# One trunk layer: gated convolution, banded attention and a SiLU FFN

A Trainium2 kernel in raw Bass, and a series of changes to it. Each change is traced through the code, then its result is given.

The kernel processes 1024 tokens of width 1024 as separate engine programs ordered only by hand-written semaphores. Each token tile is normalised on DVE, transposed on PE by `transpose_h` into PSUM, then split by ACT (`high_hT`) and DVE (`low_hT`) into a high and a low part in `hT`; weights are split the same way, and each product of two split operands is three matmuls. PSUM is used as four pairs `PP[0]` to `PP[3]` of two 512-column banks, and `banks_for_h` says which banks a transposed tile borrows. PE starts the input projections with `first_pair`, loops over the head pairs, does the output projection, and opens the FFN with `first_tiles` between the second set of transposes. `hT_psum`, `hT_hi` and `hT_done` count transposed, high-split and low-split tiles, and PE waits on `hT_done` before it reuses a bank that held such a tile.

## The inputs

The reference program's inputs, by name, type and shape:

~~~text
x: float32 [1, 1024, 1024]
w_in: float32 [1, 1024, 3072]
w_conv: float32 [1, 512, 3]
rel_bias: float32 [1, 8, 257]
g_conv_out: float32 [1, 512]
g_attn_out: float32 [1, 512]
w_out: float32 [1, 1024, 1024]
g_pre_mix: float32 [1, 1024]
g_post_mix: float32 [1, 1024]
g_pre_ffn: float32 [1, 1024]
g_post_ffn: float32 [1, 1024]
w_ffn_in: float32 [1, 1024, 5632]
w_ffn_out: float32 [1, 2816, 1024]
~~~

## The kernel

This version passes the check below. Parts that the changes do not touch are left out, as marked.

~~~python
from contextlib import ExitStack, contextmanager
import concourse.bass as bass
from concourse import mybir
F32 = mybir.dt.float32
F32R = mybir.dt.float32r
I32 = mybir.dt.int32
ALU = mybir.AluOpType
ACT = mybir.ActivationFunctionType
P = 128
EPS = 1e-6
NEG = -1e30
class Chain:
    def __init__(self, engine, sem):
        self.engine, self.sem, self.count, self.base = engine, sem, 0, 0
    def __call__(self, instruction):
        instruction.then_inc(self.sem, 1)
        self.count += 1
        self.engine.wait_ge(self.sem, self.base + self.count)
    @contextmanager
    def loop(self, i, rounds, per_round):
        before = self.count
        self.base = i * per_round
        yield
        assert self.count - before == per_round, (self.count - before, per_round)
        self.base = 0
        self.count = before + rounds * per_round
# ... lines 27 to 39 left out
def trunk_layer(nc, x, w_in, w_conv, rel_bias, g_conv_out, g_attn_out, w_out, g_pre_mix, g_post_mix,
                g_pre_ffn, g_post_ffn, w_ffn_in, w_ffn_out, out):
    _, SEQ, D = x.shape
    _, CONV, TAPS = w_conv.shape
    _, HEADS, REL = rel_bias.shape
    ATTN = g_attn_out.shape[1]
    FF = w_ffn_out.shape[1]
    HD = ATTN // HEADS
    CLIP = (REL - 1) // 2
    CHUNK = 64
    LEFT = 8 * CHUNK
    NT = SEQ // P
    KT = D // P
    PAIRS = HEADS // 2
    UNITS = 2 * NT
    BAND = LEFT + P
    STEPS = UNITS + 2
    HALF = SEQ // 2
    NF = FF // P
    assert CONV // P == PAIRS and NT == 8 and KT == 8 and HD == 64 and D == SEQ == 1024 and NF == 22
    OUT0 = 6 * PAIRS
    PASSES = [(0, 1, 2), (3, 4, 5), (6, 7)]
    ROWS = [0, 1, 2, 4, 5, 6, 7, 3]
    FIN0 = OUT0 + len(PASSES) * KT
    FOUT0 = FIN0 + 2 * NF
    NOUT = len(PASSES) * KT
# ... lines 66 to 70 left out
    x2_d = nc.dram_tensor("x2_scratch", [SEQ, D], F32, kind="Internal").ap()
    ERW = BAND + P - 1
    ext_d = nc.dram_tensor("bias_scratch", [HEADS, ERW], F32, kind="Internal").ap()
    ctx = ExitStack()
    with ctx:
        def sb(name, shape, dt=F32):
            return ctx.enter_context(nc.sbuf_tensor(name, shape, dt))
        def sem(name):
            return ctx.enter_context(nc.semaphore(name))
        hT = sb("hT", [P, 2, KT, SEQ], F32R)
        ws = sb("ws", [P, 4, 2, D], F32R)
        raw = sb("raw", [P, 2, D])
        arena = sb("arena", [P, NF * SEQ])
        misc = sb("misc", [P, 4 * BAND])
        ident = sb("ident", [P, P])
        group = sb("group", [P, 2])
        params = sb("params", [P, PAIRS, 5])
# ... lines 88 to 106 left out
        psum = ctx.enter_context(nc.psum_tensor("psum", [P, 4 * 1024], F32))
        PP = [psum[:, n * 1024:(n + 1) * 1024] for n in range(4)]
        def row(n, width=SEQ, at=0):
            return arena[:, n * SEQ + at:n * SEQ + at + width]
        yT = 0
        BIAS = 8
        QN, KN, VN, Q, K, V = 13, 14, 15, 16, 17, 18
        CV, CU, CR = 19, 20, 21
        cu = row(CU, SEQ + TAPS - 1)
        bias = arena[:, BIAS * SEQ:BIAS * SEQ + HEADS * BAND]
        s_sb = [misc[:, n * BAND:(n + 1) * BAND] for n in range(2)]
        pT = [misc[:, (2 + n) * BAND:(3 + n) * BAND] for n in range(2)]
        turned = misc[:, :].rearrange("p (h b) -> p h b", b=BAND)
        ext = row(CR, ERW)[0:HEADS, :]
        relb = row(CU, REL)[0:HEADS, :]
        JUNK = CV
        GPRE = VN
        YS, XS, GPM, GPF, H_O = (8, 9, 10), (11, 12, 17, 18), 13, 14, (15, 16)
        sil = [misc[:, n * SEQ:(n + 1) * SEQ] for n in range(2)]
        a3 = arena[:, :].rearrange("p (f s) -> p f s", s=SEQ)
        x2t = [a3[:, 2 * n:2 * n + 2, 0:HALF] for n in range(4)]
        yt = [a3[:, 8 + 2 * n:10 + 2 * n, 0:HALF] for n in range(4)]
        hflat = hT[:, :, :, :].rearrange("p a k s -> p (a k s)")
        def banks_for_h(n):
            if n < NT:
                return {5: (1536, 1024), 7: (2560, 1024)}.get(n, (1024 * (n % 3), 512) if n < 4 else (0, 512))
            return {0: (2048, 512), 1: (2048, 512), 2: (2048, 512), 3: (0, 512), 4: (1024, 512),
                    5: (512, 1024), 6: (2560, 1024), 7: (512, 1024)}[n - NT]
        def h_psum(n, half):
            at, step = banks_for_h(n)
            return psum[:, at + half * step:at + half * step + 512]
        def h_parts(part, n):
            at, step = banks_for_h(n)
            to = hT[:, part, :, n % NT * P:(n % NT + 1) * P]
            if step == 512:
                return [(psum[:, at:at + 1024].rearrange("p (k s) -> p k s", s=P), to)]
            return [(h_psum(n, half).rearrange("p (k s) -> p k s", s=P), to[:, 4 * half:4 * half + 4, :])
                    for half in range(2)]
        def split_ahead(c):
            if c < 2 * KT:
                return [c + 1]
            return [c + 1, c + 2] if c == 2 * KT else [c + 2] if c + 2 < NOUT else []
        def ffn_slot(g):
            return (2, 0, 1, 3)[g % 4]
        def mix_slot(c):
            return c % (4 if c // KT == 2 else 2)
        def a_slot(a, width, phase):
            if phase == "mix" and width <= 256:
                return tuple(ws[:, 3, a // 2, at:at + width] for at in (a % 2 * 512, a % 2 * 512 + 256))
            if phase == "mix":
                both = ws[:, 3, a, :]
            else:
                both = hflat[:, a * 1024:(a + 1) * 1024]
            return both[:, 0:width], both[:, 512:512 + width]
        x_landed = [sem(f"x_landed{n}") for n in range(NT)]
        gpre_landed = sem("gpre_landed")
# ... lines 163 to 178 left out
        hT_hi = sem("hT_hi")
        hT_done = sem("hT_done")
        proj_free = sem("proj_free")
        vT_psum = sem("vT_psum")
# ... lines 183 to 231 left out
        def keys(u):
            i = u // 2
            first = max(0, i - LEFT // P)
            return first, (i - first + 1) * P
        CONV_AT = 13
        @block.sync
        def _(sp):
            def load(slot, src):
                sp.dma_start(raw[:, slot, :].rearrange("p (k n) -> p k n", k=KT) if len(src.shape) == 3
                             else raw[:, slot, :], src).then_inc(raw_landed[slot], 16)
            def free(g):
                sp.wait_ge(w_split, g - 1)
            def col(w, at):
                return w[:, :, bass.ds(at, P)]
            def load_x(i):
                sp.dma_start(row(XS[i % 4]), x_d[i * P:(i + 1) * P, :]).then_inc(xr_landed[i % 4], 16)
            X_AFTER = {16: 4, 18: 5, 19: 6, 23: 7}
# ... lines 249 to 296 left out
        def _(pool):
            pool.dma_start(relb, rel_bias[0]).then_inc(rel_landed, 16)
            with nc.allow_non_contiguous_dma("a few small parameters"):
# ... lines 300 to 303 left out
                pool.dma_start(params[:, :, 4:5], g_attn_out[0].rearrange("(t p o) -> p t o", p=P, o=1)
                               ).then_inc(const_landed, 16)
            nc.gpsimd.memset(ident[:, :], 0.0).then_inc(consts_made, 1)
            pool.wait_ge(consts_made, 1)
            nc.gpsimd.affine_select(out=ident[:, :], in_=ident[:, :], compare_op=ALU.not_equal, fill=1.0,
# ... lines 309 to 325 left out
            def factors_to(y, v, n, done, value):
                rsqrt_steps(nc.gpsimd, chain, y, v, newt_pool[:, 0, 0:n], newt_pool[:, 1, 0:n],
                            lambda last: last.then_inc(done, 1))
                pool.wait_ge(done, value)
            def x_factors(first, end, value):
                pool.wait_ge(x_sq, end)
                v = crs[:, first:end]
                chain(nc.gpsimd.tensor_scalar(v, ssq[:, first:end], 1.0 / D, EPS, ALU.mult, ALU.add))
                factors_to(xrs[:, first:end], v, end - first, x_rs, value)
            x_factors(2, 4, 1)
            pool.wait_ge(ext_stored, 16)
# ... lines 337 to 352 left out
            def conv_norm_factors(t):
                pool.wait_ge(conv_var, t + 1)
                factors_to(crs[:, :], var[:, :], 16, conv_factors, t + 1)
            def o_norm_factors(t):
                pool.wait_ge(o_var, t + 1)
                factors_to(rst[:, :], o_eps[:, :], UNITS, o_rs, t + 1)
# ... lines 359 to 363 left out
            def norm_factor(i, sums, factors, done):
                chain(nc.gpsimd.tensor_scalar(var_pool[:, :], sums[:, i:i + 1], 1.0 / D, EPS, ALU.mult, ALU.add))
                factors_to(factors[:, i:i + 1], var_pool[:, :], 1, done, i + 1)
            def y_factor(i):
                pool.wait_ge(y_sq, i + 1)
                norm_factor(i, ssq[:, 8:16], yrs, y_rs)
            def x2_factor(i):
                pool.wait_ge(x2_sq, i + 1)
                norm_factor(i, ssq[:, 16:24], x2rs, x2_rs)
# ... lines 373 to 380 left out
            for hf in range(2):
                for n in range(4):
                    i = 4 * hf + n
                    if hf == 0:
                        pool.wait_ge(a_split, NOUT + NF)
                    else:
                        pool.wait_ge(out_ready, i - 3)
                    pool.dma_start(x2t[n], x2_d[i * P:(i + 1) * P, :].rearrange("p (a b) -> p a b", a=2)
                                   ).then_inc(x2_landed[n], 16)
                for n in range(4 if hf == 0 else 0):
                    i = 4 * hf + n
                    pool.wait_ge(out_ready, i + 1)
                    pool.dma_start(out_d[i * P:(i + 1) * P, :].rearrange("p (a b) -> p a b", a=2), yt[n]
                                   ).then_inc(out_stored[n], 16)
            for n in range(4):
                pool.wait_ge(out_stored[n], 16)
        @block.tensor
        def _(pe):
            mm = nc.tensor.matmul
            tr = nc.tensor.transpose
            def transpose_h(n, src):
                pe.wait_ge(h_ready, n + 1)
                for k in range(KT):
                    to = h_psum(n, k // 4)[:, k % 4 * P:(k % 4 + 1) * P]
                    last = tr(to, row(src)[:, k * P:(k + 1) * P], ident[:, :])
                last.then_inc(hT_psum, 1)
            def project(slot, k, pair, columns=((0, HALF), (HALF, SEQ)), signal=True):
                w = [ws[:, slot, part, k * P:(k + 1) * P] for part in range(2)]
                for wp, hp in ((0, 0), (0, 1), (1, 0)):
                    for at, end in columns:
                        last = mm(PP[pair][:, at:end], w[wp], hT[:, hp, k, at:end],
                                  start=(k == 0 and (wp, hp) == (0, 0)), stop=(k == KT - 1 and wp == 1))
                if k == KT - 1 and signal:
                    last.then_inc(chunk_used, 1)
                return last
            def scores(u):
                h, (first, n) = u % 2, keys(u)
                pair = PP[u % 3]
                for at in range(0, n, 512):
                    w = min(512, n - at)
                    last = mm(pair[:, at:at + w], row(Q, P, (u // 2) * P)[h * HD:(h + 1) * HD, :],
                              row(K, w, first * P + at)[h * HD:(h + 1) * HD, :], start=True, stop=True)
                last.then_inc(scores_psum, 1)
            def transpose_p(u):
                _, n = keys(u)
                for j in range(n // P):
                    last = tr(PP[u % 3][:, j * P:(j + 1) * P], s_sb[u % 2][:, j * P:(j + 1) * P], ident[:, :])
                last.then_inc(pT_psum, 1)
            def times_v(u):
                h, (first, n) = u % 2, keys(u)
                for j in range(n // P):
                    last = mm(PP[u % 3][:, 640:640 + HD], pT[u % 2][:, j * P:(j + 1) * P],
                              row(V, HD, (first + j) * P + h * HD), start=(j == 0), stop=(j == n // P - 1))
                last.then_inc(o_psum, 1)
            def step(t, s, groups, conv_at, post):
                mine = list(groups)
                def fill(n):
                    for _ in range(min(n, len(mine))):
                        f, k = mine.pop(0)
                        if k == 0:
                            pe.wait_ge(w_split, t * 6 + 4 + f)
                            pe.wait_ge(proj_free, t * 6 + 3 + f)
                        project((3 + f) % 2, k, 3)
                if s == 0:
                    pe.wait_ge(qk_ready, t * 2 + 2)
# ... lines 446 to 450 left out
                if s == 0:
                    fill(1)
                    pe.wait_ge(proj_free, t * 6 + 3)
                    for i in range(NT):
                        last = tr(PP[2][:, i * P:(i + 1) * P], row(VN, P, i * P), ident[:, :])
                    last.then_inc(vT_psum, 1)
                if s == 1:
                    fill(1 if post else 2)
                elif len(mine) > 1 or s >= UNITS:
                    fill(2 if len(mine) == 2 and mine[-1][1] == KT - 1 else 1)
                if s >= 2:
                    pe.wait_ge(pT_act, t * UNITS + s - 1)
# ... lines 463 to 479 left out
                if 2 <= s <= UNITS:
                    pe.wait_ge(exp_done, t * UNITS + s)
                    transpose_p(s - 1)
                if post and s == 1:
                    pe.wait_ge(oT_read, t)
            def transpose_o(t, pair):
                pe.wait_ge(o_ready, t)
                for i in range(NT):
                    last = tr(PP[pair][:, i * P:(i + 1) * P], row(CR, P, i * P), ident[:, :])
                last.then_inc(oT_psum, 1)
            def conv_stats(bank):
                for i in range(NT):
                    last = mm(bank[:, 2 * i:2 * i + 2], row(CU, P, i * P), group[:, :], start=True, stop=True)
                return last
            def conv_norms(bank, first, n):
                for b in range(n):
                    last = tr(bank[:, b * P:(b + 1) * P], row(CR, P, (first + b) * P), ident[:, :])
                return last
            def first_pair(f, at, end):
                if at == 0:
                    pe.wait_ge(w_split, f + 1)
                for k in range(KT):
                    project((2, 3, 0)[f], k, (3, 2, 1)[f], ((at, end),), end == SEQ)
            def keep_warm(n):
                for _ in range(n):
                    tr(PP[3][:, HALF:HALF + P], ident[:, :], ident[:, :])
            pe.wait_ge(consts_made, 5)
            for n in range(4):
                keep_warm((20, 0, 0, 0)[n])
                if n == 3:
                    pe.wait_ge(hT_done, 1)
                transpose_h(n, n)
            keep_warm(25)
            pe.wait_ge(hT_done, 4)
            first_pair(0, 0, HALF)
            transpose_h(4, 4)
            transpose_h(5, 5)
            first_pair(1, 0, HALF)
            pe.wait_ge(hT_done, 6)
            transpose_h(6, 6)
            transpose_h(7, 7)
            first_pair(2, 0, HALF)
            pe.wait_ge(hT_done, NT)
            for f in range(3):
                first_pair(f, HALF, SEQ)
            full = [[(s // 3, k) for k in range(8) if k // 3 == s % 3] for s in range(STEPS)]
            late = full[0:3] + [[(1, 0), (1, 1)]] + [[(1, k)] for k in range(2, 8)] + [[(2, k)] for k in range(8)]
            for s in range(2):
                step(0, s, full[s], None, False)
            with pe.Fori(0, PAIRS - 1) as t:
                for s in range(2, STEPS):
                    step(t, s, full[s], CONV_AT, False)
                for s in range(2):
                    step(t + 1, s, full[s], None, True)
            for s in range(2, STEPS):
                step(PAIRS - 1, s, late[s], None, False)
            def out_pair(i):
                return i % 4 if i < 6 else i - 4
            def down(slot, a, tiles, pairs, width, phase, first, last_k, done, signal=True):
                hi, lo = a_slot(a, width, phase)
                for n, tile in enumerate(tiles):
                    pair = PP[pairs[n]]
                    if first:
                        first(n)
                    for part, (ap, wp) in enumerate(((hi, 0), (hi, 1), (lo, 0))):
                        for half in range(2):
                            last = mm(pair[:, half * 512:(half + 1) * 512], ap[:, tile * P:(tile + 1) * P],
                                      ws[:, slot, wp, half * 512:(half + 1) * 512],
                                      start=(first is not None and part == 0), stop=(last_k and part == 2))
                    if last_k and n < len(tiles) - 1:
                        last.then_inc(done, 1)
                if signal:
                    last.then_inc(chunk_used, 1)
                return last
            pe.wait_ge(unit_free, PAIRS * UNITS + 1)
            before = {13: 0, 14: 1, 15: 2, 22: 3, 23: 4}
            for c in range(len(PASSES) * KT):
                p, m = c // KT, c % KT
                tiles = PASSES[p]
                if c in before:
                    i = before[c]
                    pe.wait_ge(y_copied, 3 if i < 3 else 6)
                    if i in (1, 2):
                        pe.wait_ge(hT_done, NT + i)
                    transpose_h(NT + i, H_O[i % 2])
                if c == 2:
# ... lines 566 to 569 left out
                    pe.wait_ge(conv_sq, PAIRS)
                    conv_stats(PP[3]).then_inc(conv_stat, 1)
                if c == 6:
                    pe.wait_ge(conv_rs, PAIRS)
                    conv_norms(PP[3], 0, NT).then_inc(conv_norm, 1)
                pe.wait_ge(w_split, OUT0 + c + 1)
                pe.wait_ge(a_split, c + 1)
                def begin(n, p=p):
                    if p == 1 and n == 0:
                        pe.wait_ge(mix_done, 1)
                    if p == 1 and n >= 1:
                        pe.wait_ge(y_copied, n)
                    if p == 2 and n == 0:
                        pe.wait_ge(hT_done, NT + 3)
                    if p == 2 and n == 1:
                        pe.wait_ge(y_copied, 4)
                down((c + 2) % 3, mix_slot(c), range(len(tiles)), [out_pair(i) for i in tiles], len(tiles) * P, "mix",
                     begin if m == 0 else None, m == KT - 1, y_psum)
            def first_tiles(c, at, end):
                if at == 0:
                    pe.wait_ge(w_split, FIN0 + c + 1)
                for k in range(KT):
                    project(ffn_slot(c), k, c, ((at, end),), end == SEQ)
            pe.wait_ge(hT_done, NT + 4)
            first_tiles(0, 0, HALF)
            pe.wait_ge(hT_done, NT + 5)
            transpose_h(NT + 5, H_O[1])
            first_tiles(1, 0, HALF)
            pe.wait_ge(y_copied, NT)
            first_tiles(2, 0, HALF)
            transpose_h(NT + 6, H_O[0])
            first_tiles(3, 0, HALF)
            pe.wait_ge(hT_done, NT + 6)
            transpose_h(NT + 7, H_O[1])
            pe.wait_ge(hT_done, NT + 7)
            first_tiles(2, HALF, 6 * P)
            pe.wait_ge(hT_done, 2 * NT)
            for c in range(4):
                first_tiles(c, 6 * P if c == 2 else HALF, SEQ)
            def ffn_in(j, par, last=False):
                pe.wait_ge(act_done, j - 1)
                for gu in range(2):
                    pe.wait_ge(w_split, j * 2 + FIN0 + gu + 1)
                    for k in range(KT):
                        done = project(ffn_slot(2 * par + gu), k, 2 * par + gu)
                        if last and gu == 1 and k < 4:
                            done.then_inc(hT_free, 1)
            with pe.Fori(1, NF // 2 - 1) as jj:
                for par in range(2):
                    ffn_in(jj * 2 + par, par)
            ffn_in(NF - 2, 0)
            ffn_in(NF - 1, 1, True)
            def ffn_out(g, c, hf, first, last_k):
                pe.wait_ge(w_split, g + 1)
                pe.wait_ge(a_split, g - FOUT0 + NOUT + 1)
                def begin(n):
                    if hf == 0:
                        pe.wait_ge(act_done, NF - 1 if n < 2 else NF)
                    else:
                        pe.wait_ge(f_copied, n + 1)
                down(ffn_slot(c), c % 4, range(4), range(4), 512, "ffn", begin if first else None, last_k, f_psum)
            for c in range(4):
                ffn_out(FOUT0 + c, c, 0, c == 0, False)
# ... lines 633 to 641 left out
            for n in range(4):
                for c in range(40, 44):
                    if n == 0:
                        pe.wait_ge(w_split, FOUT0 + c + 1)
                        pe.wait_ge(a_split, NOUT + c + 1)
                    last = down(ffn_slot(c), c % 4, (n,), (n,), 512, "ffn", None, c == 43, f_psum, False)
                last.then_inc(f_psum, 1)
        @block.scalar
        def _(act):
            go = nc.scalar.activation
            def high(g, slot, raw_slot, wait_used):
                act.wait_ge(raw_landed[raw_slot], (g // 2) * 16 + 16 if isinstance(g, int) else g)
                if wait_used is not None:
                    act.wait_ge(chunk_used, wait_used)
                go(ws[:, slot, 0, :], raw[:, raw_slot, :], ACT.Copy).then_inc(w_hi, 1)
            def high_r(landed, slot, raw_slot, wait_used):
                act.wait_ge(raw_landed[raw_slot], landed)
                act.wait_ge(chunk_used, wait_used)
                go(ws[:, slot, 0, :], raw[:, raw_slot, :], ACT.Copy).then_inc(w_hi, 1)
            last_junk = []
            def square(src, dst, acc, done):
                if last_junk:
                    act.wait_ge(*last_junk[-1])
                go(dst, src, ACT.Square, accum_out=acc).then_inc(done[0], 1)
                last_junk.append(done)
            def high_hT(n):
                act.wait_ge(hT_psum, n + 1)
                for src, dst in h_parts(0, n):
                    last = go(dst, src, ACT.Copy)
                last.then_inc(hT_hi, 1)
            def sq_x(n):
                act.wait_ge(x_landed[n], 16)
                square(row(n), row(JUNK), ssq[:, n:n + 1], (x_sq, n + 1))
            for n in range(4):
                sq_x(n)
            high_hT(0), high_hT(1), sq_x(4), high_hT(2), sq_x(5), high_hT(3)
            high(0, 2, 0, None)
            sq_x(6), sq_x(7)
            high(1, 3, 1, None)
            high_hT(4), high_hT(5)
            high(2, 0, 0, None)
            high_hT(6), high_hT(7)
            high(3, 1, 1, None)
            act.wait_ge(bias_landed, 32)
            for h in range(4):
                go(bias[:, (4 + h) * BAND:(5 + h) * BAND], turned[:, h, ::-1], ACT.Copy).then_inc(bias_turned, 1)
            scale = HD ** -0.5
            act.wait_ge(chunk_used, 1)
            go(row(Q), PP[3], ACT.Copy, scale=scale).then_inc(proj_free, 1)
            act.wait_ge(proj_free, 2)
            act.wait_ge(chunk_used, 3)
            go(row(VN), PP[1], ACT.Copy).then_inc(proj_free, 1)
            def step(t, s, evac, splits, more):
                if s < UNITS:
                    act.wait_ge(biased, t * UNITS + s + 1)
                    _, n = keys(s)
# ... lines 698 to 732 left out
            def spread_conv(t):
                act.wait_ge(conv_factors, t + 1)
                go(row(CR).rearrange("p (g d) -> p g d", d=HD),
                   crs[:, :].rearrange("p (g o) -> p g o", o=1).broadcast_to([P, 16, HD]), ACT.Copy
                   ).then_inc(conv_rs, 1)
            def square_conv(t, chunks):
                act.wait_ge(proj_free, t * 6 + 3 + chunks)
                go(row(CU), row(CV), ACT.Square).then_inc(conv_sq, 1)
# ... lines 741 to 743 left out
            with act.Fori(0, PAIRS - 1) as t:
                for s in range(2, STEPS):
                    step(t, s, evac, splits, True)
                for s in range(2):
                    step(t + 1, s, evac, splits, False)
            def split_out(c):
                split_out_w(c)
                split_out_a(c)
            def split_out_w(c):
                g = OUT0 + c
                act.wait_ge(raw_landed[g % 2], (g // 2) * 16 + 16)
                act.wait_ge(chunk_used, g - 2)
                go(ws[:, (c + 2) % 3, 0, :], raw[:, g % 2, :], ACT.Copy).then_inc(w_hi, 1)
            def split_out_a(c):
                tiles = PASSES[c // KT]
                width = len(tiles) * P
                if c >= 2:
                    last = c - 2 if c <= 2 * KT else max(c - 4, 2 * KT - 2 + (c - 2 * KT) // 2)
                    act.wait_ge(chunk_used, OUT0 + last + 1)
                if c == 6:
                    act.wait_ge(oT_read, PAIRS)
                if c == 7:
                    act.wait_ge(mix_done, 1)
                hi, _ = a_slot(mix_slot(c), width, "mix")
                go(hi, row(yT + ROWS[c % KT], width, tiles[0] * P), ACT.Copy).then_inc(a_hi, 1)
# ... lines 769 to 775 left out
            def copy_y(i):
                done, value = {0: (y_psum, 1), 1: (y_psum, 2), 2: (chunk_used, OUT0 + KT),
                               3: (y_psum, 3), 4: (y_psum, 4), 5: (chunk_used, OUT0 + 2 * KT),
                               6: (y_psum, 5), 7: (chunk_used, OUT0 + 3 * KT)}[i]
                act.wait_ge(done, value)
                if i >= 3:
                    act.wait_ge(x2_ready, i - 2)
                pair = i % 4 if i < 6 else i - 4
                go(row(YS[i % 3]), PP[pair], ACT.Copy).then_inc(y_copied, 1)
            def sq_y(i):
                act.wait_ge(y_copied, i + 1)
                square(row(YS[i % 3]), row(JUNK), ssq[:, 8 + i:9 + i], (y_sq, i + 1))
            def sq_x2(i):
                act.wait_ge(x2_ready, i + 1)
                act.dma_start(x2_d[i * P:(i + 1) * P, :], row(XS[i % 4])).then_inc(x2_stored[i % 4], 16)
                square(row(XS[i % 4]), row(JUNK), ssq[:, 16 + i:17 + i], (x2_sq, i + 1))
# ... lines 792 to 811 left out
            sq_x2(7), high_hT(NT + 6), high_hT(NT + 7)
            def ffn_in(j, landed, par, more=True):
                act.wait_ge(chunk_used, j * 2 + FIN0 + 1)
                if not isinstance(j, int) or j >= 2:
                    act.wait_ge(act_done, j - 1)
                go(sil[par], PP[2 * par], ACT.Silu).then_inc(silu_done, 1)
                if more:
                    for gu in range(2):
                        high_r(landed, ffn_slot(2 * par + gu), gu, j * 2 + FIN0 + 1 + gu)
            for j in range(2):
                ffn_in(j, (FIN0 // 2 + j + 2) * 16 + 16, j)
# ... lines 823 to 826 left out
            ffn_in(NF - 1, None, 1, False)
            def ffn_high(g, landed, c, hf, f, with_w=True):
                if isinstance(g, int) and g < FOUT0 + 4:
                    act.wait_ge(hT_free, c + 1)
                else:
                    act.wait_ge(chunk_used, g - 3)
                hi, _ = a_slot(c % 4, 512, "ffn")
                go(hi, arena[:, bass.ds(f * SEQ + hf * HALF, HALF)], ACT.Copy).then_inc(a_hi, 1)
                if with_w:
                    high_r(landed, ffn_slot(c + 2), c % 2, g - 1)
            def copy_f(n):
                act.wait_ge(*((f_psum, n + 1) if n < 3 else (chunk_used, FOUT0 + NF)))
                go(yt[n], PP[n].rearrange("p (a b) -> p a b", a=2), ACT.Copy).then_inc(f_copied, 1)
            def sq_f(i):
                if i < 4:
                    act.wait_ge(f_copied, i + 1)
                    square(yt[i], junk3, ssq[:, 24 + i:25 + i], (f_sq, i + 1))
                else:
                    act.wait_ge(f_psum, i)
                    square(PP[i - 4], sil[1], ssq[:, 24 + i:25 + i], (f_sq, i + 1))
            junk3 = sil[1].rearrange("p (a b) -> p a b", a=2)
            def landed_of(c):
                return ((FOUT0 + 2 + c) // 2) * 16 + 16
            for c in range(4):
                ffn_high(FOUT0 + c, landed_of(c), c, 0, c)
# ... lines 852 to 869 left out
        def _(dve):
            chain = Chain(dve, dve_seq)
            ts, tt, stt = nc.vector.tensor_scalar, nc.vector.tensor_tensor, nc.vector.scalar_tensor_tensor
            def rsqrt(dst, v, n):
                y, a = dst, newt[:, 0:n]
                chain(ts(y.bitcast(I32), v.bitcast(I32), -0.5, float(0x5F3759DF), ALU.mult, ALU.add))
                for _ in range(3):
                    chain(tt(a, y, y, ALU.mult))
                    chain(stt(a, a, -0.5, v, ALU.mult, ALU.mult))
                    chain(stt(y, a, 1.5, y, ALU.add, ALU.mult))
            def low(n_hi, slot, raw_slot):
                dve.wait_ge(w_hi, n_hi)
                tt(ws[:, slot, 1, :], raw[:, raw_slot, :], ws[:, slot, 0, :].bitcast(F32),
                   ALU.subtract).then_inc(w_split, 1)
            def low_hT(n):
                dve.wait_ge(hT_hi, n + 1)
                for (src, dst), (_, hi) in zip(h_parts(1, n), h_parts(0, n)):
                    last = tt(dst, src, hi.bitcast(F32), ALU.subtract)
                last.then_inc(hT_done, 1)
            dve.wait_ge(gpre_landed, 16)
            def norm_x(n):
                if n >= 2:
                    dve.wait_ge(x_rs, n // 2)
                stt(row(n), row(n), xrs[:, n:n + 1], row(GPRE), ALU.mult, ALU.mult).then_inc(h_ready, 1)
            dve.wait_ge(x_sq, 2)
            chain(ts(var[:, 0:2], ssq[:, 0:2], 1.0 / D, EPS, ALU.mult, ALU.add))
            rsqrt(xrs[:, 0:2], var[:, 0:2], 2)
            norm_x(0), norm_x(1), low_hT(0), norm_x(2), low_hT(1), norm_x(3), low_hT(2), low_hT(3)
            low(1, 2, 0)
            norm_x(4), norm_x(5)
            low(2, 3, 1)
            norm_x(6), norm_x(7), low_hT(4), low_hT(5)
            low(3, 0, 0)
            low_hT(6), low_hT(7)
            low(4, 1, 1)
            dve.wait_ge(hT_done, NT)
            dve.wait_ge(const_landed, 48)
            nc.vector.memset(gate[:, :], 0.0).then_inc(unit_free, 1)
            dve.wait_ge(proj_free, 1)
            dve.wait_ge(chunk_used, 2)
            nc.vector.tensor_copy(row(K), PP[2]).then_inc(proj_free, 1)
            dve.wait_ge(proj_free, 2)
            nc.vector.memset(nmax[:, :], 0.0).then_inc(qk_ready, 2)
            dve.wait_ge(bias_ready, 2)
            def step(t, s, evac, taps, splits, conv_at, more, post):
                if s == 0 and post:
                    chain(stt(o_eps[:, :], lsum[:, :], EPS, lsum[:, :], ALU.mult, ALU.mult))
                if s == 2:
# ... lines 918 to 941 left out
                if s >= 2:
# ... lines 943 to 947 left out
                    if conv_at and s in (conv_at + 2, conv_at + 3):
                        at = 512 * (s - conv_at - 2)
                        chain(stt(arena[:, bass.ds(t * SEQ + at, 512)], bank[:, 0:512], cur[:, 3:4],
                                  row(CV, 512, at), ALU.mult, ALU.mult))
                    nc.vector.tensor_copy(o_raw[:, u // 2, (u % 2) * HD:(u % 2 + 1) * HD],
                                          bank[:, 640:640 + HD]).then_inc(unit_free, 1)
                if s in evac and t is not last_pair:
                    read_chunk(t, evac[s])
                if s in taps:
                    n = taps.index(s)
                    if n == 0:
                        chain(ts(row(CV), cu[:, 0:SEQ], cur[:, 0:1], None, ALU.mult))
                    else:
                        chain(stt(row(CV), cu[:, n:n + SEQ], cur[:, n:n + 1], row(CV), ALU.mult, ALU.add))
                if t is last_pair:
                    if s in splits:
# ... lines 964 to 986 left out
            def split_in(t, f):
                g = 3 + f
                low(t * 6 + g + 1, g % 2, g % 2)
            def read_chunk(t, f):
                dve.wait_ge(chunk_used, t * 6 + 4 + f)
                if f == 1:
                    nc.vector.memset(cu[:, 0:TAPS - 1], 0.0)
                    tt(cu[:, TAPS - 1:TAPS - 1 + SEQ], PP[3], row(CV), ALU.mult).then_inc(proj_free, 1)
                    dve.wait_ge(proj_free, t * 6 + 3 + 2)
                else:
                    conv_out(t, f + 1)
            def conv_out(t, chunks):
                tt(row(CV), PP[3], row(CV), ALU.mult).then_inc(proj_free, 1)
                dve.wait_ge(proj_free, t * 6 + 3 + chunks)
            def o_norm(t):
                dve.wait_ge(o_sq, t * UNITS)
                tt(o_eps[:, :], o_eps[:, :], osq[:, :], ALU.add).then_inc(o_var, 1)
            def o_scale(t):
                dve.wait_ge(o_rs, t)
                if not isinstance(t, int):
                    dve.wait_ge(conv_rs, t)
                    dve.wait_ge(o_psum, t * UNITS)
                tt(row(CR).rearrange("p (u d) -> p u d", d=HD),
                   o_raw[:, :, :].rearrange("p i (h d) -> p (i h) d", h=2),
                   rst[:, :].rearrange("p (u o) -> p u o", o=1).broadcast_to([P, UNITS, HD]),
                   ALU.mult).then_inc(o_ready, 1)
                dve.wait_ge(o_ready, t)
            def o_finish(t, pair):
                dve.wait_ge(oT_psum, t)
                ts(arena[:, bass.ds((t + PAIRS - 1) * SEQ, SEQ)], pair, cur[:, 4:5], None, ALU.mult
                   ).then_inc(oT_read, 1)
                dve.wait_ge(oT_read, t)
            last_pair = PAIRS - 1
            def split_out(c):
                g = OUT0 + c
                low(g + 1, (c + 2) % 3, g % 2)
                split_out_a(c)
            def split_out_a(c):
                tiles = PASSES[c // KT]
                width = len(tiles) * P
                hi, lo = a_slot(mix_slot(c), width, "mix")
                dve.wait_ge(a_hi, c + 1)
                tt(lo, row(yT + ROWS[c % KT], width, tiles[0] * P), hi.bitcast(F32), ALU.subtract
                   ).then_inc(a_split, 1)
# ... lines 1031 to 1044 left out
            def norm_y(i):
                dve.wait_ge(y_rs, i + 1)
                y, xs = row(YS[i % 3]), row(XS[i % 4])
                chain(stt(y, y, yrs[:, i:i + 1], row(GPM), ALU.mult, ALU.mult))
                dve.wait_ge(xr_landed[i % 4], 16 * (i // 4) + 16)
                tt(xs, y, xs, ALU.add).then_inc(x2_ready, 1)
            def norm_x2(i):
                dve.wait_ge(x2_rs, i + 1)
                if i >= 2:
                    dve.wait_ge(hT_psum, NT + i - 1)
                stt(row(H_O[i % 2]), row(XS[i % 4]), x2rs[:, i:i + 1], row(GPF), ALU.mult, ALU.mult
                    ).then_inc(h_ready, 1)
            def conv_last_stats(_):
                dve.wait_ge(conv_stat, 1)
                ts(var[:, :], PP[3][:, 0:16], 1.0 / HD, EPS, ALU.mult, ALU.add).then_inc(conv_var, 1)
            def conv_last(_):
                dve.wait_ge(conv_norm, 1)
                stt(row(PAIRS - 1), PP[3], cur[:, 3:4], row(CV), ALU.mult, ALU.mult).then_inc(mix_done, 1)
                dve.wait_ge(mix_done, 1)
            def attn_last(_):
                o_finish(PAIRS, PP[3])
# ... lines 1066 to 1089 left out
            for n in range(4):
                dve.wait_ge(x2_stored[n], 16 * (NT // 4))
            def ffn_in(j, par, more=True):
                if more:
                    low(j * 2 + FIN0 + 5, ffn_slot(2 * par), 0)
                dve.wait_ge(silu_done, j + 1)
                dve.wait_ge(chunk_used, j * 2 + FIN0 + 2)
                tt(arena[:, bass.ds(j * SEQ, SEQ)], sil[par], PP[2 * par + 1], ALU.mult).then_inc(act_done, 1)
                if more:
                    low(j * 2 + FIN0 + 6, ffn_slot(2 * par + 1), 1)
# ... lines 1100 to 1104 left out
            ffn_in(NF - 2, 0)
            def ffn_low(g, c, hf, f, with_w=True):
                hi, lo = a_slot(c % 4, 512, "ffn")
                dve.wait_ge(a_hi, g - FOUT0 + NOUT + 1)
                tt(lo, arena[:, bass.ds(f * SEQ + hf * HALF, HALF)], hi.bitcast(F32), ALU.subtract
                   ).then_inc(a_split, 1)
                if with_w:
                    low(g + 3, ffn_slot(c + 2), c % 2)
            def norm_f(i):
                n, hf = i % 4, i // 4
                dve.wait_ge(f_sq, i + 1)
                chain(ts(var[:, 0:1], ssq[:, 24 + i:25 + i], 1.0 / D, EPS, ALU.mult, ALU.add))
                rsqrt(rst[:, 0:1], var[:, 0:1], 1)
                if hf:
                    dve.wait_ge(out_stored[n], 16)
                y = PP[n].rearrange("p (a b) -> p a b", a=2) if hf else yt[n]
                chain(stt(yt[n], y, rst[:, 0:1], sil[0].rearrange("p (a b) -> p a b", a=2), ALU.mult, ALU.mult))
                dve.wait_ge(x2_landed[n], 16 * hf + 16)
                tt(yt[n], yt[n], x2t[n], ALU.add).then_inc(out_ready, 1)
# ... lines 1124 to 1147 left out
_INS = ["x", "w_in", "w_conv", "rel_bias", "g_conv_out", "g_attn_out", "w_out", "g_pre_mix", "g_post_mix",
        "g_pre_ffn", "g_post_ffn", "w_ffn_in", "w_ffn_out"]
def kernel(**inputs):
# ... lines 1151 to 1155 left out
    for name in _INS:
        a = np.ascontiguousarray(inputs[name])
        arrays[f"in_{name}"] = a
        args.append(nc.dram_tensor(f"in_{name}", a.shape, mybir.dt.from_np(a.dtype), kind="ExternalInput").ap())
    out = nc.dram_tensor("out_0", inputs["x"].shape, F32, kind="ExternalOutput").ap()
# ... lines 1161 to 1163 left out
~~~

## The check

Each version is built for the chip and then run in the instruction-level simulator with its race detector on. The run must end, and the outputs must be finite and agree with the reference within bounds. A version can fail by a data race (a PSUM bank conflict among them), a semaphore race, a deadlock, NaN or inf, wrong values, a read of memory that it has not written, or a refusal by the build. The simulator fills memory that was never written with NaN and refuses most reads of bytes that still belong to an earlier tile.

## Change 1, to the kernel above

~~~diff
--- before.py
+++ after.py
@@ -129,7 +129,7 @@
         hflat = hT[:, :, :, :].rearrange("p a k s -> p (a k s)")
         def banks_for_h(n):
             if n < NT:
-                return {5: (1536, 1024), 7: (2560, 1024)}.get(n, (1024 * (n % 3), 512) if n < 4 else (0, 512))
+                return {5: (1536, 1024), 7: (2560, 1024)}.get(n, (1024 * (n % 4), 512) if n < 4 else (0, 512))
             return {0: (2048, 512), 1: (2048, 512), 2: (2048, 512), 3: (0, 512), 4: (1024, 512),
                     5: (512, 1024), 6: (2560, 1024), 7: (512, 1024)}[n - NT]
         def h_psum(n, half):
@@ -404,11 +404,12 @@
                     to = h_psum(n, k // 4)[:, k % 4 * P:(k % 4 + 1) * P]
                     last = tr(to, row(src)[:, k * P:(k + 1) * P], ident[:, :])
                 last.then_inc(hT_psum, 1)
-            def project(slot, k, pair, columns=((0, HALF), (HALF, SEQ)), signal=True):
+            def project(slot, k, pair, halves=(0, 1), signal=True):
                 w = [ws[:, slot, part, k * P:(k + 1) * P] for part in range(2)]
                 for wp, hp in ((0, 0), (0, 1), (1, 0)):
-                    for at, end in columns:
-                        last = mm(PP[pair][:, at:end], w[wp], hT[:, hp, k, at:end],
+                    for half in halves:
+                        last = mm(PP[pair][:, half * HALF:(half + 1) * HALF], w[wp],
+                                  hT[:, hp, k, half * HALF:(half + 1) * HALF],
                                   start=(k == 0 and (wp, hp) == (0, 0)), stop=(k == KT - 1 and wp == 1))
                 if k == KT - 1 and signal:
                     last.then_inc(chunk_used, 1)
@@ -495,33 +496,26 @@
                 for b in range(n):
                     last = tr(bank[:, b * P:(b + 1) * P], row(CR, P, (first + b) * P), ident[:, :])
                 return last
-            def first_pair(f, at, end):
-                if at == 0:
+            def first_pair(f, half):
+                if half == 0:
                     pe.wait_ge(w_split, f + 1)
                 for k in range(KT):
-                    project((2, 3, 0)[f], k, (3, 2, 1)[f], ((at, end),), end == SEQ)
-            def keep_warm(n):
-                for _ in range(n):
-                    tr(PP[3][:, HALF:HALF + P], ident[:, :], ident[:, :])
+                    project((2, 3, 0)[f], k, (3, 2, 1)[f], (half,), half == 1)
             pe.wait_ge(consts_made, 5)
             for n in range(4):
-                keep_warm((20, 0, 0, 0)[n])
-                if n == 3:
-                    pe.wait_ge(hT_done, 1)
                 transpose_h(n, n)
-            keep_warm(25)
             pe.wait_ge(hT_done, 4)
-            first_pair(0, 0, HALF)
+            first_pair(0, 0)
             transpose_h(4, 4)
             transpose_h(5, 5)
-            first_pair(1, 0, HALF)
+            first_pair(1, 0)
             pe.wait_ge(hT_done, 6)
             transpose_h(6, 6)
             transpose_h(7, 7)
-            first_pair(2, 0, HALF)
+            first_pair(2, 0)
             pe.wait_ge(hT_done, NT)
             for f in range(3):
-                first_pair(f, HALF, SEQ)
+                first_pair(f, 1)
             full = [[(s // 3, k) for k in range(8) if k // 3 == s % 3] for s in range(STEPS)]
             late = full[0:3] + [[(1, 0), (1, 1)]] + [[(1, k)] for k in range(2, 8)] + [[(2, k)] for k in range(8)]
             for s in range(2):
@@ -585,27 +579,25 @@
                         pe.wait_ge(y_copied, 4)
                 down((c + 2) % 3, mix_slot(c), range(len(tiles)), [out_pair(i) for i in tiles], len(tiles) * P, "mix",
                      begin if m == 0 else None, m == KT - 1, y_psum)
-            def first_tiles(c, at, end):
-                if at == 0:
+            def first_tiles(c, half):
+                if half == 0:
                     pe.wait_ge(w_split, FIN0 + c + 1)
                 for k in range(KT):
-                    project(ffn_slot(c), k, c, ((at, end),), end == SEQ)
+                    project(ffn_slot(c), k, c, (half,), half == 1)
             pe.wait_ge(hT_done, NT + 4)
-            first_tiles(0, 0, HALF)
+            first_tiles(0, 0)
             pe.wait_ge(hT_done, NT + 5)
             transpose_h(NT + 5, H_O[1])
-            first_tiles(1, 0, HALF)
+            first_tiles(1, 0)
             pe.wait_ge(y_copied, NT)
-            first_tiles(2, 0, HALF)
+            first_tiles(2, 0)
             transpose_h(NT + 6, H_O[0])
-            first_tiles(3, 0, HALF)
+            first_tiles(3, 0)
             pe.wait_ge(hT_done, NT + 6)
             transpose_h(NT + 7, H_O[1])
-            pe.wait_ge(hT_done, NT + 7)
-            first_tiles(2, HALF, 6 * P)
             pe.wait_ge(hT_done, 2 * NT)
             for c in range(4):
-                first_tiles(c, 6 * P if c == 2 else HALF, SEQ)
+                first_tiles(c, 1)
             def ffn_in(j, par, last=False):
                 pe.wait_ge(act_done, j - 1)
                 for gu in range(2):
~~~

The change moves the fourth early transpose to PP[3], removes keep_warm with the hT_done wait inside that loop, and makes project, first_pair and first_tiles work in whole halves. Two things are to be checked: whether high_hT(3) and low_hT(3) have read PP[3] before first_pair(0, 0) writes it, and whether every first_tiles(c, 1) follows the reads of the transposes left in those second halves.

With `1024 * (n % 4)`, tile 3 starts at column 3072 and fills PP[3], banks 6 and 7, while tiles 0 to 2 fill PP[0] to PP[2]. `low_hT(3)` waits for `hT_hi` 4, which `high_hT(3)` gives after its read, then reads the same banks and adds to `hT_done`. PE executes `pe.wait_ge(hT_done, 4)` before `first_pair(0, 0)`. `low_hT(4)` needs `transpose_h(4)`, which stands behind that wait, so the four increments belong to tiles 0 to 3. Both reads of PP[3] are over before bank 6 is written.

In the FFN part, tiles NT + 5 and NT + 7 use banks 1 and 3, the latter after `pe.wait_ge(hT_done, NT + 6)`, and tile NT + 6 uses banks 5 and 7. These are the second halves of the four pairs. Every `first_tiles(c, 1)` stands after `pe.wait_ge(hT_done, 2 * NT)`. `low_hT` adds one per tile, so 16 covers all of them: every bank has been read out, and columns 512 to 1023 of `hT` are complete.

Verdict: it passes the check.

Result: the version passed the check.

## Change 2, to the kernel above

~~~diff
--- before.py
+++ after.py
@@ -601,11 +601,11 @@
             first_tiles(3, 0, HALF)
             pe.wait_ge(hT_done, NT + 6)
             transpose_h(NT + 7, H_O[1])
-            pe.wait_ge(hT_done, NT + 7)
-            first_tiles(2, HALF, 6 * P)
+            first_tiles(0, HALF, 6 * P)
             pe.wait_ge(hT_done, 2 * NT)
-            for c in range(4):
-                first_tiles(c, 6 * P if c == 2 else HALF, SEQ)
+            first_tiles(0, 6 * P, SEQ)
+            for c in range(1, 4):
+                first_tiles(c, HALF, SEQ)
             def ffn_in(j, par, last=False):
                 pe.wait_ge(act_done, j - 1)
                 for gu in range(2):
@@ -674,8 +674,9 @@
                 square(row(n), row(JUNK), ssq[:, n:n + 1], (x_sq, n + 1))
             for n in range(4):
                 sq_x(n)
-            high_hT(0), high_hT(1), sq_x(4), high_hT(2), sq_x(5), high_hT(3)
+            high_hT(0), high_hT(1)
             high(0, 2, 0, None)
+            high_hT(2), sq_x(4), high_hT(3), sq_x(5)
             sq_x(6), sq_x(7)
             high(1, 3, 1, None)
             high_hT(4), high_hT(5)
@@ -894,8 +895,9 @@
             dve.wait_ge(x_sq, 2)
             chain(ts(var[:, 0:2], ssq[:, 0:2], 1.0 / D, EPS, ALU.mult, ALU.add))
             rsqrt(xrs[:, 0:2], var[:, 0:2], 2)
-            norm_x(0), norm_x(1), low_hT(0), norm_x(2), low_hT(1), norm_x(3), low_hT(2), low_hT(3)
+            norm_x(0), norm_x(1), low_hT(0), norm_x(2), low_hT(1)
             low(1, 2, 0)
+            norm_x(3), low_hT(2), low_hT(3)
             norm_x(4), norm_x(5)
             low(2, 3, 1)
             norm_x(6), norm_x(7), low_hT(4), low_hT(5)
~~~

The change starts the FFN's second halves with part of chunk 0 instead of chunk 2, without the hT_done wait for NT + 7, and moves the first weight split earlier on ACT and DVE. Two things are to be checked: whether ACT and DVE still make progress with high(0, 2, 0) and low(1, 2, 0) moved up, and whether transpose_h(NT + 7)'s output is read before first_tiles(0, HALF, 6 * P) writes PP[0].

On ACT, `high(0, 2, 0, None)` now follows `high_hT(1)`; it waits for `raw_landed[0]` to reach 16 and for no PE semaphore. On DVE, `low(1, 2, 0)` follows `low_hT(1)` and waits for `w_hi` 1, which that call gives. `norm_x(3)` comes next and supplies the fourth `h_ready` for `transpose_h(3)`. The PE's other wait there, `hT_done` 1, is met by `low_hT(0)`, which stands ahead of the moved line on DVE, as the `high_hT(0)` that it needs does on ACT. The waits form no circle here.

`banks_for_h(NT + 7)` is `(512, 1024)`, so `transpose_h(NT + 7, H_O[1])` fills columns 512 to 1023, bank 1, and 1536 to 2047, bank 3. `high_hT(NT + 7)` reads both once `hT_psum` is 16. `first_tiles(0, HALF, 6 * P)` writes `PP[0]` columns 512 to 767, bank 1, and waits on `w_split` only `if at == 0`. The PE's last `hT_done` wait before these matmuls is for NT + 6 = 14, which covers tiles 0 to 13. Nothing orders these matmuls after ACT's read of bank 1, so PE and ACT can use it together, and slices k = 0 and 1 of the tile can be overwritten unread.

Verdict: it fails with a data race.

Result: the version failed with a data race.

~~~text
PsumBankConflict: PSUM bank conflict (core 0): Activation READ(psum) and the earlier PE WRITE(psum) both use PSUM bank 1, partitions 0-31, and nothing orders them: the earlier instruction is PE instruction #2514 and engine Activation is only synchronized with PE instructions through #2509. Two engines may not access one 2048-byte PSUM bank within the same 32-partition quadrant at the same time, reads included and whether or not their bytes overlap (here partitions 0-127 on PE and 0-127 on Activation): the bank is one single-ported RAM per partition and the hardware does not arbitrate. On trn2 the NEFF runs to completion and NRT reports TRAINIUM_NC_ERROR_TYPE_PSUM_COLLISION (NRT_EXEC_COMPLETED_WITH_ERR, code 1004), a colliding read can return corrupted data and a colliding Activation or DVE write is mostly dropped; measured for every pairing of a PE write, an Activation read or write and a DVE read or write in one block, clean across quadrants and across banks. Order the two with a semaphore wait, or put them on different banks. (neuron-cc's scheduler fences such pairs, in a pass concourse does not run; Tile serializes the accesses to each PSUM bank.)
[cut]
~~~

## Change 3, to the kernel above

~~~diff
--- before.py
+++ after.py
@@ -500,18 +500,14 @@
                     pe.wait_ge(w_split, f + 1)
                 for k in range(KT):
                     project((2, 3, 0)[f], k, (3, 2, 1)[f], ((at, end),), end == SEQ)
-            def keep_warm(n):
-                for _ in range(n):
-                    tr(PP[3][:, HALF:HALF + P], ident[:, :], ident[:, :])
             pe.wait_ge(consts_made, 5)
-            for n in range(4):
-                keep_warm((20, 0, 0, 0)[n])
-                if n == 3:
-                    pe.wait_ge(hT_done, 1)
+            for n in range(3):
                 transpose_h(n, n)
-            keep_warm(25)
+            pe.wait_ge(hT_done, 2)
+            first_pair(0, 0, 2 * P)
+            transpose_h(3, 3)
             pe.wait_ge(hT_done, 4)
-            first_pair(0, 0, HALF)
+            first_pair(0, 2 * P, HALF)
             transpose_h(4, 4)
             transpose_h(5, 5)
             first_pair(1, 0, HALF)
~~~

The change drops keep_warm and splits the first half of first_pair(0), running its first two tiles' columns before transpose_h(3). Two things are to be checked: whether w_split can reach 1 before transpose_h(3) has been issued, and whether the columns 0 to 2 * P of PP[3] keep their sums when the second part starts its accumulation in the same bank.

`first_pair(0, 0, 2 * P)` has `at == 0`, so PE waits there for `w_split` 1. The first increment is that of `low(1, 2, 0)`, which stands on DVE behind `low_hT(3)` and needs `w_hi` 1. The first `w_hi` comes from `high(0, 2, 0, None)`, which stands on ACT behind `high_hT(3)`. That call waits for `hT_psum` 4, and the fourth increment belongs to `transpose_h(3)`, which PE issues only after this `first_pair` part.

Tiles 0 to 2 need no weights, so `pe.wait_ge(hT_done, 2)` passes and `hT_psum`, `hT_hi` and `hT_done` reach 3, with `w_hi` and `w_split` at 0. PE then waits for DVE, DVE in `low_hT(3)` for `hT_hi` 4, ACT for `hT_psum` 4, and only PE can add that. The circle is closed.

The sums are not at fault. The first part's 8 × 3 matmuls all precede the second part's start, and the Trainium skill's page "PSUM — Partial Sum Buffer" states that such a start clears the bank's written bits, not data. The kernel never gets that far.

Verdict: it deadlocks.

Result: the version deadlocked.

~~~text
DeadlockException: Deadlock detected!
simulate(): machine quiescent with 66 timeline(s) still parked — deadlock:
  core 0 I-1052: parked on DeviceAcquire { device: Engine { engine: PE, component: WAIT_STAGE }, role: OTHER, parts: DeviceParts { mask: 65535, mode: 0 } }
  core 0 I-1052: parked on SemWait { wait: SyncWait { sync_type: semaphore, id: 120, ant_name: Some("w_split"), wait_mode: sem_ge_imm, wait_value: Some(1), wait_reg: None }, receive_overhead_ns: 29 }
  core 0 I-1053: parked on DeviceAcquire { device: Engine { engine: PE, component: WAIT_STAGE }, role: OTHER, parts: DeviceParts { mask: 65535, mode: 0 } }
  core 0 I-1054: parked on DeviceAcquire { device: Engine { engine: PE, component: WAIT_STAGE }, role: OTHER, parts: DeviceParts { mask: 65535, mode: 0 } }
[cut]
~~~

## Change 4, to the kernel above

~~~diff
--- before.py
+++ after.py
@@ -500,18 +500,14 @@
                     pe.wait_ge(w_split, f + 1)
                 for k in range(KT):
                     project((2, 3, 0)[f], k, (3, 2, 1)[f], ((at, end),), end == SEQ)
-            def keep_warm(n):
-                for _ in range(n):
-                    tr(PP[3][:, HALF:HALF + P], ident[:, :], ident[:, :])
             pe.wait_ge(consts_made, 5)
-            for n in range(4):
-                keep_warm((20, 0, 0, 0)[n])
-                if n == 3:
-                    pe.wait_ge(hT_done, 1)
+            for n in range(3):
                 transpose_h(n, n)
-            keep_warm(25)
+            pe.wait_ge(hT_done, 2)
+            first_pair(0, 0, 2 * P)
+            transpose_h(3, 3)
             pe.wait_ge(hT_done, 4)
-            first_pair(0, 0, HALF)
+            first_pair(0, 2 * P, HALF)
             transpose_h(4, 4)
             transpose_h(5, 5)
             first_pair(1, 0, HALF)
@@ -674,8 +670,9 @@
                 square(row(n), row(JUNK), ssq[:, n:n + 1], (x_sq, n + 1))
             for n in range(4):
                 sq_x(n)
-            high_hT(0), high_hT(1), sq_x(4), high_hT(2), sq_x(5), high_hT(3)
+            high_hT(0), high_hT(1)
             high(0, 2, 0, None)
+            high_hT(2), sq_x(4), high_hT(3), sq_x(5)
             sq_x(6), sq_x(7)
             high(1, 3, 1, None)
             high_hT(4), high_hT(5)
@@ -894,8 +891,9 @@
             dve.wait_ge(x_sq, 2)
             chain(ts(var[:, 0:2], ssq[:, 0:2], 1.0 / D, EPS, ALU.mult, ALU.add))
             rsqrt(xrs[:, 0:2], var[:, 0:2], 2)
-            norm_x(0), norm_x(1), low_hT(0), norm_x(2), low_hT(1), norm_x(3), low_hT(2), low_hT(3)
+            norm_x(0), norm_x(1), low_hT(0), norm_x(2), low_hT(1)
             low(1, 2, 0)
+            norm_x(3), low_hT(2), low_hT(3)
             norm_x(4), norm_x(5)
             low(2, 3, 1)
             norm_x(6), norm_x(7), low_hT(4), low_hT(5)
~~~

The change drops keep_warm, runs part of first_pair(0) before transpose_h(3), and moves the first weight split earlier on ACT and DVE. Two things are to be checked: whether w_split can reach 1 without any step that depends on transpose_h(3), and whether the sums in columns 0 to 2 * P of PP[3] survive the second part's start in the same bank.

`w_split` gets its first increment from `low(1, 2, 0)`, now on DVE directly after `low_hT(1)` and ahead of `norm_x(3)` and `low_hT(2)`. It waits for `w_hi` 1, given by `high(0, 2, 0, None)`, now on ACT directly after `high_hT(1)`. That call waits for `raw_landed[0]` at 16 and for no PE semaphore. Everything ahead of the two calls needs from PE at most `hT_psum` 2, which `transpose_h(1)` supplies. So `first_pair(0, 0, 2 * P)` gets its weights, `transpose_h(3)` follows, and its own needs are met: `h_ready` 4 by `norm_x(3)`, and PP[0] free through `pe.wait_ge(hT_done, 2)`.

The first part puts 8 × 3 matmuls into columns 0 to 255 of bank 6, reading `hT` tiles 0 and 1, and all are issued before the second part. The second part starts again at k = 0 for columns 256 to 511. The Trainium skill's page "PSUM — Partial Sum Buffer" states that this clears the bank's written bits and leaves its data. No later matmul of this projection writes columns 0 to 255, so the sums stay. `end == SEQ` is false for both parts, so `chunk_used` still rises once.

Verdict: it passes the check.

Result: the version passed the check.

## Change 5, to the kernel above

~~~diff
--- before.py
+++ after.py
@@ -129,7 +129,7 @@
         hflat = hT[:, :, :, :].rearrange("p a k s -> p (a k s)")
         def banks_for_h(n):
             if n < NT:
-                return {5: (1536, 1024), 7: (2560, 1024)}.get(n, (1024 * (n % 3), 512) if n < 4 else (0, 512))
+                return {5: (1536, 1024), 7: (2560, 1024)}.get(n, (1024 * (n % 4), 512) if n < 4 else (0, 512))
             return {0: (2048, 512), 1: (2048, 512), 2: (2048, 512), 3: (0, 512), 4: (1024, 512),
                     5: (512, 1024), 6: (2560, 1024), 7: (512, 1024)}[n - NT]
         def h_psum(n, half):
@@ -500,16 +500,9 @@
                     pe.wait_ge(w_split, f + 1)
                 for k in range(KT):
                     project((2, 3, 0)[f], k, (3, 2, 1)[f], ((at, end),), end == SEQ)
-            def keep_warm(n):
-                for _ in range(n):
-                    tr(PP[3][:, HALF:HALF + P], ident[:, :], ident[:, :])
             pe.wait_ge(consts_made, 5)
             for n in range(4):
-                keep_warm((20, 0, 0, 0)[n])
-                if n == 3:
-                    pe.wait_ge(hT_done, 1)
                 transpose_h(n, n)
-            keep_warm(25)
             pe.wait_ge(hT_done, 4)
             first_pair(0, 0, HALF)
             transpose_h(4, 4)
~~~

The change gives the fourth early transpose PP[3] instead of PP[0] and removes keep_warm and the hT_done wait before that transpose. Two things are to be checked: whether transposes 0 to 3 write only banks with no unread data now that the wait is gone, and whether high_hT(3) and low_hT(3) finish reading PP[3] before first_pair(0, 0, HALF) writes it.

`1024 * (n % 4)` gives tiles 0 to 3 the start columns 0, 1024, 2048 and 3072, so each fills a pair of its own, PP[0] to PP[3]. These four `transpose_h` calls are the PE's first PSUM writes, since `keep_warm`, which wrote `PP[3][:, HALF:HALF + P]`, is gone with its calls. No bank takes a second tile before `pe.wait_ge(hT_done, 4)`, so there is no unread data that an earlier wait would have to protect; `h_ready` orders the inputs.

`high_hT(3)` reads banks 6 and 7 after `hT_psum` 4 and then adds to `hT_hi`. `low_hT(3)` waits for `hT_hi` 4, reads the same banks and adds to `hT_done`. `low_hT(4)` depends on `transpose_h(4)`, behind the PE's wait, so the count of 4 is made up of tiles 0 to 3. Both reads end before `first_pair(0, 0, HALF)` writes bank 6. The same wait frees PP[0] for `transpose_h(4)` and banks 3 and 5 for `transpose_h(5)`, and bank 7 is written next by `transpose_h(7)`, later still.

Verdict: it passes the check.

Result: the version passed the check.

## Change 6, on top of change 1

~~~diff
--- before.py
+++ after.py
@@ -129,7 +129,7 @@
         hflat = hT[:, :, :, :].rearrange("p a k s -> p (a k s)")
         def banks_for_h(n):
             if n < NT:
-                return {5: (1536, 1024), 7: (2560, 1024)}.get(n, (1024 * (n % 4), 512) if n < 4 else (0, 512))
+                return {5: (1536, 1024), 7: (2560, 1024)}.get(n, (1024 * (n % 3), 512) if n < 4 else (0, 512))
             return {0: (2048, 512), 1: (2048, 512), 2: (2048, 512), 3: (0, 512), 4: (1024, 512),
                     5: (512, 1024), 6: (2560, 1024), 7: (512, 1024)}[n - NT]
         def h_psum(n, half):
~~~

The change returns the fourth early transpose from PP[3] to PP[0], leaving the PE instruction stream without an hT_done wait ahead of it. Two things are to be checked: whether the h_ready wait in transpose_h(3) orders its write of PP[0] after the reads by high_hT(0) and low_hT(0), and whether tile 3 has been read from PP[0] before transpose_h(4) writes there.

`1024 * (n % 3)` puts tile 3 at column 0, in PP[0], which still holds tile 0 until ACT and DVE have read it. `transpose_h(3)` waits for `h_ready` 4. Each `norm_x` adds one, and DVE's order is `norm_x(0), norm_x(1), low_hT(0), norm_x(2), low_hT(1), norm_x(3)`. The Trainium skill's page "PSUM — Partial Sum Buffer" states that the VectorE queue is strict FIFO and that an engine's own increment fires on completion. The fourth `h_ready` therefore follows `low_hT(0)`, which had waited for `hT_hi` 1, given after the read of `high_hT(0)`. Both reads of PP[0] are over before the new tile is written.

Tile 3 is then read by `high_hT(3)` and, after `hT_hi` 4, by `low_hT(3)`, which adds to `hT_done`. PE runs `pe.wait_ge(hT_done, 4)` and `first_pair(0, 0)` before `transpose_h(4, 4)`, which writes PP[0] again. `low_hT(4)` cannot count early, because it needs that very transpose. So the four increments are tiles 0 to 3, and PP[0] is free. `first_pair(0, 0)` itself writes bank 6, which now holds no tile.

Verdict: it passes the check.

Result: the version passed the check.
